# A change to a kernel

A Trainium2 kernel in Tile. Each change is traced through the code before it is run; then its result is given, and at the end why.

## The inputs

From the reference program:

~~~python
D_MODEL = 1024
BATCH = 1
SEQ = 1024
DEPTH = 1
CHUNK = 64
N_META = 16
Q_BLOCK = 128
D_CONV = 512
CONV_WIDTH = 31
N_HEADS = 8
QK_NOPE = 64
QK_ROPE = 32
V_HEAD = 64
D_ATTN = N_HEADS * V_HEAD
Q_LORA = 384
KV_LORA = 256
ROPE_THETA = 10000.0
D_MIX = D_CONV + D_ATTN
D_IN = 2 * D_CONV + Q_LORA + KV_LORA + QK_ROPE
D_FF = 2816
FFN_CONV_WIDTH = 3
EPS = 1e-6
NEG = -1e30
kernel_name = 'hymba_conformer_mla_convffn_block'
_first_inputs = setup_inputs
_narrow_inputs = setup_inputs
~~~

The reference program's inputs, by name, type and shape:

~~~text
x: float32 [1, 1024, 1024]
meta_tokens: float32 [16, 1024]
mix_norm_g: float32 [1, 1024]
w_in: float32 [1, 1024, 1696]
q_norm_g: float32 [1, 384]
w_uq: float32 [1, 384, 768]
kv_norm_g: float32 [1, 256]
w_ukv: float32 [1, 256, 1024]
conv_w: float32 [1, 31, 512]
conv_b: float32 [1, 512]
conv_ln_g: float32 [1, 512]
conv_ln_b: float32 [1, 512]
conv_out_g: float32 [1, 512]
attn_out_g: float32 [1, 512]
w_out: float32 [1, 1024, 1024]
ffn_norm_g: float32 [1, 1024]
w_ffn_up: float32 [1, 1024, 5632]
ffn_conv_w: float32 [1, 3, 5632]
ffn_conv_b: float32 [1, 5632]
w_ffn_down: float32 [1, 2816, 1024]
final_norm_g: float32 [1024]
~~~

## The kernel

This version passes the check below. Parts that the changes do not touch are left out, as marked.

~~~python
from contextlib import ExitStack
import numpy as np
import concourse.bass as bass
import concourse.tile as tile
from concourse import mybir
from concourse.masks import make_identity
from concourse._compat import with_exitstack
F32 = mybir.dt.float32
F32R = mybir.dt.float32r
I32 = mybir.dt.int32
AF = mybir.ActivationFunctionType
ALU = mybir.AluOpType
AX = mybir.AxisListType
PSUM = bass.MemoryType.PSUM
DRAM = bass.MemoryType.DRAM
P = 128
D = 1024
SEQ = 1024
NMETA = 16
T = NMETA + SEQ
TP = T + 16
Q0 = 14
NQ = T - Q0
CHUNK = 64
DC = 512
NTAP = 31
H = 8
DN = 64
DR = 32
DV = 64
QL = 384
KL = 256
FF = 2816
NFF = FF // P
EPS = 1e-6
NEG = -(2.0 ** 100)
SCALE = float((DN + DR) ** -0.5)
ROPE_THETA = 10000.0
NPAGES = 43
KT = [(0, 80)] + [(80 + 128 * i, 128) for i in range(7)] + [(976, 80)]
KG = [(0, 3), (3, 6), (6, 9)]
QT = [(16 + 128 * j, 128) for j in range(8)]
BLK = [(14, 336), (336, 720), (720, 1040)]
UNITS = [
    [(14, 336), (336, 720), (720, 1040)],
    [(80, 560), (560, 1040)],
    [(208, 620), (620, 1040)],
    [(336, 720), (720, 1040)],
    [(464, 720), (720, 1040)],
    [(592, 1040)],
    [(720, 1040)],
    [(848, 1040)],
    [(912, 1040)],
]
UCH = [(0, 342), (342, 684), (684, 1026)]
def mask_rows():
    pos = np.arange(TP)
    chunk = np.where(pos < NMETA, 0, 1 + (pos - NMETA) // CHUNK)
    real = pos < T
    qrows, krows = [], []
    for c in range(16):
        qrows.append(chunk == c)
        krows.append(chunk == c + 1)
    for qc, kc in (((3,), (4, 5)), ((9,), (10, 11)), ((14, 15), (16,))):
        qrows.append(np.isin(chunk, qc))
        krows.append(np.isin(chunk, kc))
    qm = np.where(np.array(qrows) & real, np.float32(NEG), np.float32(0)).astype(np.float32)
    km = (np.array(krows + [np.ones(TP, bool)]) & real).astype(np.float32)
    return qm, km
NMASK = 19
RM = DN + DR + NMASK
def rope_tables():
    inv_freq = (1.0 / (np.float32(ROPE_THETA) ** (np.arange(0, DR, 2, dtype=np.float32) / np.float32(DR)))).astype(np.float32)
    ang = np.arange(TP, dtype=np.float32)[:, None] * inv_freq[None, :]
    return np.cos(ang).astype(np.float32), np.sin(ang).astype(np.float32)
@with_exitstack
def block_kernel(ctx: ExitStack, tc: tile.TileContext, a: dict, out: bass.AP):
    nc = tc.nc
    V, S, G, PE, SY = nc.vector, nc.scalar, nc.gpsimd, nc.tensor, nc.sync
    cpool = ctx.enter_context(tc.tile_pool(name="consts", bufs=1))
    pages = ctx.enter_context(tc.tile_pool(name="pages", bufs=NPAGES))
    tiny = ctx.enter_context(tc.tile_pool(name="tiny", bufs=16))
    psum = ctx.enter_context(tc.tile_pool(name="psum", bufs=8, space=PSUM))
    dram = ctx.enter_context(tc.tile_pool(name="dram", bufs=1, space=DRAM))
    front = ExitStack()
    small = front.enter_context(tc.tile_pool(name="small", bufs=2))
    make = ExitStack()
    early = make.enter_context(tc.tile_pool(name="early", bufs=3))
    prob = []
    back = []
    cnt = [0]
    def nm(s):
        cnt[0] += 1
        return f"{s}_{cnt[0]}"
    def page(name, shape, dt=F32):
        return pages.tile(shape, dt, name=nm(name), tag="pg")
    def aux(name, shape, dt=F32):
        if not back:
            return page(name, shape, dt)
        return back[0].tile(shape, dt, name=nm(name), tag="aux")
    def halfpage(name, shape):
        return small.tile(shape, F32, name=nm(name), tag="half", bufs=1)
    def ea(name, tag, shape):
        return early.tile(shape, F32, name=nm(name), tag=tag)
    def pb(name, tag, shape, dt=F32):
        return prob[0].tile(shape, dt, name=nm(name), tag=tag, bufs=3 if tag == "p32" else 4)
    def ti(name, n=16):
        return tiny.tile([P, n], F32, name=nm(name), tag="ti")
    def bank(name):
        return psum.tile([P, 512], F32, name=nm(name), tag="b")
    def f(x):
        return x.bitcast(F32)
    ident = cpool.tile([P, P], F32, name="ident")
    make_identity(nc, ident)
    cosq = cpool.tile([P, 9, 16], F32, name="cosq")
    mixT = cpool.tile([P, 8], F32, name="mixT")
    sinq = cpool.tile([P, 9, 16], F32, name="sinq")
    krall = early.tile([P, 9, 2, 16], F32, name="krall", bufs=1)
    G.memset(krall, 0.0)
    latT = cpool.tile([P, 5], F32, name="latT")
    outT = cpool.tile([P, 8], F32, name="outT")
    convw = cpool.tile([P, 4, NTAP + 1], F32, name="convw")
    convc = cpool.tile([P, 4, 15], F32, name="convc")
    ffnw = cpool.tile([P, 2 * NFF, 4], F32, name="ffnw")
    def transpose(dst, src, n):
        PE.transpose(out=dst, in_=src, identity=ident[:n, :n])
    def mm3(ps, terms, first=True, last=True):
        n = len(terms)
        for i, (wh, wl, xh, xl) in enumerate(terms):
            PE.matmul(ps, lhsT=wh, rhs=xh, start=(first and i == 0), stop=False)
            PE.matmul(ps, lhsT=wh, rhs=xl, start=False, stop=False)
            PE.matmul(ps, lhsT=wl, rhs=xh, start=False, stop=(last and i == n - 1))
    def split_ps(hi, lo, ps):
        S.activation(hi, ps, AF.Copy)
        V.tensor_tensor(lo, ps, f(hi), ALU.subtract)
    epst = cpool.tile([P, 1], F32, name="epst")
    G.memset(epst, EPS)
    def rsqrt(r, ss, scale, w, n=P, eps=EPS, root=False, eng=V):
        v, t = ti("v", w)[:n], ti("t", w)[:n]
        if root:
            S.activation(t, ss, AF.Sqrt, scale=scale, bias=epst[:n])
            V.reciprocal(r, t)
        else:
            i = ti("i", w)[:n]
            V.tensor_scalar(v, ss, scale, eps, ALU.mult, ALU.add)
            V.tensor_scalar(i.bitcast(I32), v.bitcast(I32), 1, None, ALU.logical_shift_right)
            V.tensor_scalar(r.bitcast(I32), i.bitcast(I32), -1, 0x5F3759DF, ALU.mult, ALU.add)
        eng.tensor_scalar(v, ss, -0.5 * scale, -0.5 * eps, ALU.mult, ALU.add)
        for _ in range(1 if root else 3):
            if w == 1:
                V.scalar_tensor_tensor(t, r, r, v, ALU.mult, ALU.mult)
            else:
                eng.tensor_tensor(t, r, r, ALU.mult)
                eng.tensor_tensor(t, t, v, ALU.mult)
            if eng is V:
                V.scalar_tensor_tensor(r, t, 1.5, r, ALU.add, ALU.mult)
            else:
                eng.tensor_scalar(t, t, 1.5, None, ALU.add)
                eng.tensor_tensor(r, t, r, ALU.mult)
    w_in_k = a["w_in"].rearrange("(k p) c -> p k c", p=P)
    queue, ready = [], {}
    def want(key, src, shape):
        queue.append((key, src, shape))
    for m in range(4):
        want(("g", m), a["w_ag"][4 + m], [P, 8, P])
        want(("a", m), a["w_ag"][m], [P, 8, P])
    for k0 in (0, 3, 6):
        kk = min(3, 8 - k0)
        want(("kv", k0), w_in_k[:, k0:k0 + kk, 2 * DC + QL:], [P, kk, KL + DR])
    for k0 in (0, 2, 4, 6):
        want(("cq", k0), w_in_k[:, k0:k0 + 2, 2 * DC:2 * DC + QL], [P, 2, QL])
        want("uqr", a["w_uqr"].rearrange("(k p) c -> p k c", p=P), [P, 3, 256])
    uqn = a["w_uqn"].rearrange("(k p) c -> p k c", p=P)
    want(("uqn", 0), uqn[:, :, :256], [P, 3, 256])
    want("uk", a["w_uk"].rearrange("(k p) c -> p k c", p=P), [P, 2, 512])
    want(("uqn", 1), uqn[:, :, 256:], [P, 3, 256])
    want("uv", a["w_uv"].rearrange("(k p) c -> p k c", p=P), [P, 2, 512])
    for k in range(8):
        want(("out", k), a["w_out"][k * P:(k + 1) * P], [P, D])
    for i in range(NFF):
        want(("up", i), a["w_up"][i], [P, 8, P])
        want(("up", NFF + i), a["w_up"][NFF + i], [P, 8, P])
    for half in range(2):
        for k in range(NFF):
            want(("down", half, k), a["w_down"][k * P:(k + 1) * P], [P, D])
    at = {key: i for i, (key, _, _) in enumerate(queue)}
    loaded, issued, raws = [0], [0], {}
    def load(upto):
        while loaded[0] < min(upto, len(queue)):
            key, src, shape = queue[loaded[0]]
            loaded[0] += 1
            raws[key] = aux("raw", shape)
            SY.dma_start(out=raws[key], in_=src)
    def fetch(upto, eng=None):
        while issued[0] < min(upto, len(queue)):
            key, src, shape = queue[issued[0]]
            issued[0] += 1
            load(issued[0])
            raw = raws.pop(key)
            new = aux if key == ("up", 2 * NFF - 1) else page
            wh, wl = new("wh", shape, F32R), new("wl", shape, F32R)
            if key[0] == "out":
                V.tensor_scalar(raw, raw, outT[:, key[1]:key[1] + 1], None, ALU.mult)
            if eng is None:
                S.activation(wh, raw, AF.Copy)
            else:
                eng.tensor_copy(wh, raw)
            G.tensor_tensor(wl, raw, f(wh), ALU.subtract)
            ready[key] = (wh, wl)
    def weight(key, ahead=3):
        fetch(at[key] + 1 + ahead)
        return ready[key]
    def load_x(i):
        pos, n = KT[i]
        xt = page("xt", [P, D])
        if i == 0:
            SY.dma_start(out=xt[:NMETA], in_=a["meta_tokens"])
            SY.dma_start(out=xt[NMETA:80], in_=a["x"][0:64])
        elif i == 8:
            G.memset(xt[64:80], 0.0)
            SY.dma_start(out=xt[:64], in_=a["x"][960:1024])
        else:
            SY.dma_start(out=xt, in_=a["x"][pos - NMETA:pos - NMETA + n])
        return xt
    ACH = [(0, 336), (336, 720), (720, 1040)]
    accs = []
    def glu(m, c, u, ahead=3):
        gh, gl = weight(("g", m), ahead)
        ah, al = weight(("a", m), ahead)
        c0, c1 = ACH[c]
        w = c1 - c0
        pg_ = bank("pg")
        mm3(pg_[:, :w], [(gh[:, k], gl[:, k], nH[k][:, c0:c1], nL[k][:, c0:c1]) for k in range(8)])
        sg = ea("sg", "sg", [P, w])
        S.activation(sg, pg_[:, :w], AF.Sigmoid)
        pa = bank("pa")
        mm3(pa[:, :w], [(ah[:, k], al[:, k], nH[k][:, c0:c1], nL[k][:, c0:c1]) for k in range(8)])
        return V.tensor_tensor(u[:, 16 + c0:16 + c1], pa[:, :w], sg, ALU.mult).ins
    def glu_page():
        u = page("u", [P, TP])
        G.memset(u[:, :16], 0.0)
        return u
    def conv31(m, u):
        acc = page("acc", [P, NQ])
        accs.append(acc)
        n = NQ // 2
        even, odd = u[:, 0:TP:2], u[:, 1:TP:2]
        y0, y1 = acc[:, 0:NQ:2], acc[:, 1:NQ:2]
        d = halfpage("d", [P, TP // 2 - 1])
        V.tensor_scalar(y1, odd[:, 15:15 + n], convw[:, m, 30:31], convw[:, m, 31:32], ALU.mult, ALU.add)
        for k in range(15):
            V.scalar_tensor_tensor(y1, odd[:, k:k + n], convc[:, m, k:k + 1], y1, ALU.mult, ALU.add)
        V.tensor_tensor(d, even[:, 1:], odd[:, :TP // 2 - 1], ALU.subtract)
        V.tensor_tensor(even, even, odd, ALU.subtract)
        for k in range(16):
            V.scalar_tensor_tensor(y0, even[:, k:k + n], convw[:, m, 2 * k:2 * k + 1], y0 if k else y1, ALU.mult, ALU.add)
        for k in range(15):
            V.scalar_tensor_tensor(y1, d[:, k:k + n], convw[:, m, 2 * k + 1:2 * k + 2], y1, ALU.mult, ALU.add)
    nH, nL = [], []
    us = []
# ... lines 261 to 263 left out
    SY.dma_start(out=mixT, in_=a["mix_norm_gT"])
# ... lines 265 to 268 left out
    def stats_x(g):
        ss, xns = ti("ss", 3), []
        stats[g] = ss, xns
        if g == 2:
            G.memset(ss, 1.0)
        for j, i in enumerate(range(*KG[g])):
            n = KT[i][1]
            xn = page("xn", [P, D])
            xns.append(xn)
            S.activation(xn[:n], x_tiles[i][:n], AF.Square, accum_out=ss[:n, j:j + 1])
            yield
    stats = {}
    def norm_x(g):
        ss, xns = stats[g]
        r = ti("r", 3)
        rsqrt(r, ss, 1.0 / D, 3, root=(g == 1))
        for j, i in enumerate(range(*KG[g])):
            n = KT[i][1]
            V.tensor_scalar(xns[j][:n], x_tiles[i][:n], r[:n, j:j + 1], None, ALU.mult)
        return xns
    def norm_each(g):
        xns = []
        for i in range(*KG[g]):
            n = KT[i][1]
            xn, ss, r = page("xn", [P, D]), ti("ss", 1), ti("r", 1)
            S.activation(xn[:n], x_tiles[i][:n], AF.Square, accum_out=ss[:n])
            rsqrt(r[:n], ss[:n], 1.0 / D, 1, n, root=True)
            V.tensor_scalar(xn[:n], x_tiles[i][:n], r[:n], None, ALU.mult)
            xns.append(xn)
        return xns
# ... lines 299 to 321 left out
        for _ in stats_x(1):
# ... lines 323 to 326 left out
        for _ in range(2):
# ... lines 328 to 335 left out
    SY.dma_start(out=convw, in_=a["conv_wb"])
    SY.dma_start(out=cosq, in_=a["cos"].rearrange("(i p) c -> p i c", p=P))
    SY.dma_start(out=sinq, in_=a["sin"].rearrange("(i p) c -> p i c", p=P))
    SY.dma_start(out=latT, in_=a["lat_gT"])
    SY.dma_start(out=outT, in_=a["out_gT"])
    SY.dma_start(out=ffnw, in_=a["ffn_conv_wb"])
# ... lines 342 to 352 left out
    def glu3(c):
        if c == 0:
            us.append(glu_page())
        glu(3, c, us[-1])
        if c == 2:
            conv31(3, us[-1])
    def rope(dst, ps, i, n, g):
        ta = ea("ropea", "ta", [P, g, 2, 16])
        tb = ea("ropeb", "tb", [P, g, 2, 16])
        cb = cosq[:n, i, :].unsqueeze(1).unsqueeze(1).broadcast_to([n, g, 2, 16])
        sb = sinq[:n, i, :].unsqueeze(1).broadcast_to([n, g, 16])
        V.tensor_tensor(ta[:n], ps, cb, ALU.mult)
        V.tensor_tensor(tb[:n, :, 0, :], ps[:, :, 1, :], sb, ALU.mult)
        V.tensor_tensor(tb[:n, :, 1, :], ps[:, :, 0, :], sb, ALU.mult)
        G.tensor_tensor(dst[:, :, 0, :], ta[:n, :, 0, :], tb[:n, :, 0, :], ALU.subtract)
        G.tensor_tensor(dst[:, :, 1, :], ta[:n, :, 1, :], tb[:n, :, 1, :], ALU.add)
    class Latent:
        def __init__(self, name, width, step, extra):
            self.name, self.width, self.step, self.extra = name, width, step, extra
            self.tot = width + extra
            self.cH, self.cL = [], []
            self.work = {}
# ... lines 375 to 441 left out
    def rot_multiply(g, odd):
        rts = []
        wrh, wrl = weight("uqr", 4)
        for i in range(*KG[g]):
            pos, n = KT[i]
            ps = bank("pr")
            mm3(ps[:n, :256], [(cqH[k][:, pos:pos + n], cqL[k][:, pos:pos + n], wrh[:, k], wrl[:, k]) for k in range(3)])
            rt = ea("rt", "odd" if odd else "even", [P, 256])
            rope(rt[:n].rearrange("p (g x c) -> p g x c", g=H, x=2), ps[:n, :256].rearrange("p (g x c) -> p g x c", g=H, x=2), i, n, H)
            rts.append(rt)
        return rts
# ... lines 453 to 466 left out
    def rot(g, odd):
        rts[g] = rot_multiply(g, odd)
# ... lines 469 to 476 left out
    for i, step in enumerate(steps):
# ... lines 478 to 480 left out
    qmask_d = dram.tile([NMASK, TP], F32, name="qmask_d")
    kmask_d = dram.tile([NMASK + 1, TP], F32, name="kmask_d")
    SY.dma_start(out=qmask_d, in_=a["qmask"])
    SY.dma_start(out=kmask_d, in_=a["kmask"])
    qh_d = dram.tile([H, DN + DR, T], F32, name="qh_d")
    ql_d = dram.tile([H, DN + DR, T], F32, name="ql_d")
    kh_d = dram.tile([H, DN, TP], F32, name="kh_d")
    kl_d = dram.tile([H, DN, TP], F32, name="kl_d")
    krh_d = dram.tile([DR, TP], F32, name="krh_d")
    krl_d = dram.tile([DR, TP], F32, name="krl_d")
    SY.dma_start(out=krh_d, in_=f(kvH[2]))
    SY.dma_start(out=krl_d, in_=f(kvL[2]))
    mix_a_pages, mix_b_pages = {}, {}
    def mix_page(pages_, t, name):
        j = t // 2
        if j not in pages_:
            pages_[j] = page(name, [P, 2, DC] if t < 8 else [2, 1, DC])
        return pages_[j]
    def mixa(t):
        return mix_page(mix_a_pages, t, "mixa")[:P if t < 8 else 2, t % 2]
    def mixb(t):
        return mix_page(mix_b_pages, t, "mixb")[:P if t < 8 else 2, t % 2]
    first = []
# ... lines 504 to 517 left out
        SY.dma_start(out=f(kh)[DN:DN + DR], in_=krh_d)
        SY.dma_start(out=f(qh)[DN + DR:RM, Q0:T], in_=qmask_d[:, Q0:T])
        SY.dma_start(out=f(kh)[DN + DR:RM + 1], in_=kmask_d)
# ... lines 521 to 527 left out
        SY.dma_start(out=f(kl)[DN:], in_=krl_d)
        return qh, ql, kh, kl
    def spill_rotary():
        for h in range(2, H):
            q, r0 = h // 4, slice((h % 4) * DR, (h % 4 + 1) * DR)
            SY.dma_start(out=qh_d[h, DN:, Q0:T], in_=f(rqH[q])[r0, Q0:T])
            SY.dma_start(out=ql_d[h, DN:, Q0:T], in_=f(rqL[q])[r0, Q0:T])
    anchor = [None]
    def max_pass(tiles):
# ... lines 537 to 555 left out
        pt = bank("mt")
        PE.transpose(out=pt[:9, :P], in_=m, identity=ident)
        mr = small.tile([9, P], F32R, name=nm("mr"), tag="mr")
        S.activation(mr, pt[:9, :P], AF.Copy, scale=-1.0)
        SY.dma_start(out=f(qh)[RM:RM + 1, 16:T], in_=f(mr)[:8])
        shifts.append(SY.dma_start(out=f(qh)[RM:RM + 1, Q0:16], in_=f(mr)[8:9, :2]).ins)
    stream = [(h, i, c0, c1) for h in range(H) for i in range(9) for c0, c1 in UNITS[i]]
    LAST = (2, 5, 8)
    accb, oTs, probs = {}, {}, {}
    def score(u):
        h, i, c0, c1 = u
# ... lines 567 to 569 left out
        R = DN + DR
        ps = bank("st")
# ... lines 572 to 586 left out
    PLV = [4, 4, 4, 3, 3, 2, 2, 2]
    def weigh(u):
        h, i, c0, c1 = u
# ... lines 590 to 593 left out
        for b, (lo, hi) in enumerate(BLK):
# ... lines 595 to 604 left out
            if i == LAST[b]:
                if b == 0:
                    oTs[h] = page("oT", [DV + 1, TP])
                S.activation(oTs[h][:, lo:hi], accb[h, b][:DV + 1, :hi - lo], AF.Copy)
    def collect(h):
        oT = oTs.pop(h)
        for t0, t1 in ((0, 4), (4, 8), (8, 9)):
            pt = bank("ot")
            pv = pt.rearrange("p (t d) -> p t d", d=P)
            for t in range(t0, t1):
                q, n = (16 + 128 * t, P) if t < 8 else (Q0, 2)
                transpose(pv[:n, t - t0, :DV + 1], oT[:, q:q + n], DV + 1)
            n = P if t0 < 8 else 2
            rc = ti("rc", 4)
            V.reciprocal(rc[:n, :t1 - t0], pv[:n, :t1 - t0, DV])
            for t in range(t0, t1, 2):
                m = min(2, t1 - t)
                dst = mix_page(mix_b_pages, t, "mixb")[:n, :m, h * DV:(h + 1) * DV]
                V.tensor_tensor(dst, pv[:n, t - t0:t - t0 + m, :DV], rc[:n, t - t0:t - t0 + m].unsqueeze(2).broadcast_to([n, m, DV]), ALU.mult)
    def pair(pr):
        for kind in ((1, 0) if pr == 0 else (0, 1)):
            if kind == 0:
                wh, wl = weight(("uqn", pr // 2), 1)
                o = (pr % 2) * P
                terms = [(wh[:, k, o:o + P], wl[:, k, o:o + P], cqH[k], cqL[k]) for k in range(3)]
                chunks = [(14, 356), (356, 698), (698, 1040)]
            else:
                wh, wl = weight("uk", 1)
                o = pr * P
                terms = [(wh[:, k, o:o + P], wl[:, k, o:o + P], kvH[k], kvL[k]) for k in range(2)]
                chunks = [(0, 352), (352, 704), (704, 1056)]
            sh, sl = page("sh", [P, TP], F32R), page("sl", [P, TP], F32R)
            for c0, c1 in chunks:
                ps = bank("pq")
                mm3(ps[:, :c1 - c0], [(w0, w1, xh[:, c0:c1], xl[:, c0:c1]) for w0, w1, xh, xl in terms])
                split_ps(sh[:, c0:c1], sl[:, c0:c1], ps[:, :c1 - c0])
                yield
            if pr == 0:
                first.insert(0, (sh, sl))
            elif pr == 3:
                late.append((kind, sh, sl))
            else:
                spill(pr, kind, sh, sl)
    late, shifts = [], []
    def spill(pr, kind, sh, sl):
        for j in range(2):
            h, rows = 2 * pr + j, slice(j * DN, (j + 1) * DN)
            if kind == 0:
                SY.dma_start(out=qh_d[h, :DN, Q0:T], in_=f(sh)[rows, Q0:T])
                SY.dma_start(out=ql_d[h, :DN, Q0:T], in_=f(sl)[rows, Q0:T])
            else:
                SY.dma_start(out=kh_d[h], in_=f(sh)[rows])
                SY.dma_start(out=kl_d[h], in_=f(sl)[rows])
    order = [8, 0, 1, 2, 3, 4, 5, 6, 7]
    def conv_branch():
        lng = page("lng", [P, D])
        SY.dma_start(out=lng[:, :DC], in_=a["conv_ln_g"].partition_broadcast(P))
        SY.dma_start(out=lng[:, DC:], in_=a["conv_ln_b"].partition_broadcast(P))
        mv, rv = ti("mv", 18), ti("rv", 9)
        mvv = mv.rearrange("p (t c) -> p t c", c=2)
        G.memset(mv, 1.0)
        for t in order:
            q, n = (2 + 128 * t, P) if t < 8 else (0, 2)
            y = mixa(t)
            pt = bank("ut")
            for c in range(4):
                transpose(pt[:n, c * P:(c + 1) * P], accs[c][:, q:q + n], P)
            st = ti("st", 6)
            V.bn_stats(st[:n], pt[:n])
            V.bn_aggr(mvv[:n, t], st[:n])
            V.scalar_tensor_tensor(y, pt[:n], mvv[:n, t, 0:1], lng[:n, :DC], ALU.subtract, ALU.mult)
            yield
        rsqrt(rv, mvv[:, :, 1], 1.0, 9)
        yield
        for t in order:
            n = P if t < 8 else 2
            y = mixa(t)
            V.scalar_tensor_tensor(y, y, rv[:n, t:t + 1], lng[:n, DC:], ALU.mult, ALU.add)
            th = page("th", [P, DC])
            S.activation(th[:n], y, AF.Tanh, scale=0.5)
            V.scalar_tensor_tensor(y, th[:n], 1.0, y, ALU.add, ALU.mult)
            yield
    h_d = dram.tile([SEQ, D], F32, name="h_d")
    KP = [(0, 3), (3, 6), (6, 8)]
    n2H, n2L = [None] * 3, [None] * 3
    def mix_part(t, g, mH, mL):
        n = P if t < 8 else 2
        y = (mixb if g else mixa)(t)
        pt = bank("mt")
        pv = pt.rearrange("p (k c) -> p k c", c=P)
        for k in range(4):
            transpose(pv[:, k, :n], y[:, k * P:(k + 1) * P], n)
        ks = slice(4 * g, 4 * g + 4)
        if t == 8:
            split_ps(mH[:, ks, :n], mH[:, ks, LOW:LOW + n], pv[:, :, :n])
        else:
            split_ps(mH[:, ks], mL[:, ks], pv)
    mixes = {}
    LOW = 32
    ra, rb = ti("ra", 9), ti("rb", 9)
    def branch_norm(r, mix, eps):
        ss = ti("ss", 9)
        G.memset(ss, 1.0)
        for t in order:
            n = P if t < 8 else 2
            j = halfpage("junk", [P, DC])
            S.activation(j[:n], mix(t), AF.Square, accum_out=ss[:n, t:t + 1])
        rsqrt(r, ss, 1.0 / DC, 9, eps=eps)
    def mix_a(t):
        mH = page("mH", [P, 8, P], F32R)
        if t == 8:
            G.memset(f(mH), 0.0)
            mL = None
        else:
            mL = page("mL", [P, 8, P], F32R)
        mixes[t] = (mH, mL)
        mix_part(t, 0, mH, mL)
    def mix_b(t):
        mix_part(t, 1, *mixes[t])
    def up_row(m):
        return aux("row", [P, NQ])
    def up_mm(m, row, c):
        held = 18 + (m if m < NFF else m - NFF + 1) + 2 * (m < 2 * NFF - 1)
        wh, wl = weight(("up", m), max(m == NFF - 1, min(3, (NPAGES - held) // 2)))
        c0, c1 = UCH[c]
        ps = bank("up")
        mm3(ps[:, :342], [(wh[:, k], wl[:, k], n2H[c][k // 3][:, k % 3], n2L[c][k // 3][:, k % 3]) for k in range(8)])
        S.activation(row[:, c0:c1], ps[:, :342], AF.Copy)
    def up_all(m):
        row = up_row(m)
        for c in range(3):
            up_mm(m, row, c)
        return row
    def project(t, g):
        mH, mL = mixes[t]
        pss = [bank("po") for _ in range(2)]
        for hf in range(2):
            cs = slice(hf * 512, hf * 512 + 512)
            ws = [weight(("out", k), 0) for k in range(4 * g, 4 * g + 4)]
            if t < 8:
                mm3(pss[hf], [(mH[:, 4 * g + k], mL[:, 4 * g + k], wh[:, cs], wl[:, cs]) for k, (wh, wl) in enumerate(ws)])
            else:
                for k, w in enumerate(ws):
                    for j in range(2):
                        PE.matmul(pss[hf], lhsT=mH[:, 4 * g + k], rhs=w[j][:, cs], start=(k + j == 0), stop=(k == 3 and j == 1))
        return pss
    def residual(t):
        q, n = (2 + 128 * t, P) if t < 8 else (0, 2)
        ht = aux("ht", [P, D])
        if t < 8:
            SY.dma_start(out=ht, in_=a["x"][t * P:(t + 1) * P])
        else:
            SY.dma_start(out=ht[:2], in_=a["meta_tokens"][14:16])
        return t, q, n, ht
    def add_branch(t, q, n, ht, pss, r):
        for hf in range(2):
            cs = slice(hf * 512, hf * 512 + 512)
            V.scalar_tensor_tensor(ht[:n, cs], pss[hf][:n], r[:n, t:t + 1], ht[:n, cs], ALU.mult, ALU.add)
            if t == 8:
                lo = page("lo", [n, 512])
                S.activation(lo, pss[hf][LOW:LOW + n], AF.Copy)
                V.scalar_tensor_tensor(ht[:n, cs], lo, r[:n, t:t + 1], ht[:n, cs], ALU.mult, ALU.add)
    def ffn_norm(t, q, n, ht):
        if t < 8:
            SY.dma_start(out=h_d[t * P:(t + 1) * P], in_=ht)
        n2 = aux("n2", [P, D])
        ss, r = ti("ss", 1), ti("r", 1)
        S.activation(n2[:n], ht[:n], AF.Square, accum_out=ss[:n])
        rsqrt(r[:n], ss[:n], 1.0 / D, 1, n)
        V.scalar_tensor_tensor(n2[:n], ht[:n], r[:n], ffng[:n], ALU.mult, ALU.mult)
        return q, n, n2
    def spread(q, n, n2):
        for g, (k0, k1) in enumerate(KP):
            pt = bank("nt")
            pv = pt.rearrange("p (k c) -> p k c", c=P)
            for k in range(k0, k1):
                transpose(pv[:, k - k0, :n], n2[:n, k * P:(k + 1) * P], n)
            for c, (c0, c1) in enumerate(UCH):
                b0, b1 = max(c0, q), min(c1, q + n)
                if b0 >= b1:
                    continue
                if n2H[c] is None:
                    n2H[c], n2L[c] = [None] * 3, [None] * 3
                if n2H[c][g] is None:
                    n2H[c][g] = page("n2H", [P, k1 - k0, 342], F32R)
                    n2L[c][g] = page("n2L", [P, k1 - k0, 342], F32R)
                split_ps(n2H[c][g][:, :, b0 - c0:b1 - c0], n2L[c][g][:, :, b0 - c0:b1 - c0], pv[:, :k1 - k0, b0 - q:b1 - q])
    slots = {}
    for j, _ in enumerate(pair(0)):
        if j == 4:
            rot_transpose(2, rts[2])
    slots[0], slots[1] = load_head(0), load_head(1)
    spill_rotary()
    for _ in pair(1):
        pass
    fill = max_pass(slots[0])
    for pr in (2, 3):
        for j, _ in enumerate(pair(pr)):
            next(fill, None)
            if pr == 3 and j % 2 == 0:
                next(fill, None)
    wvh, wvl = weight("uv", 0)
    vH, vL = [], []
    for i in range(9):
        if i == 3:
            next(fill, None)
        pos, n = KT[i]
        j = i % 2
# ... lines 813 to 821 left out
        G.memset(f(l_)[:, j, :, DV:], 0.0)
        ps = bank("pv")
        mm3(ps[:n], [(kvH[k][:, pos:pos + n], kvL[k][:, pos:pos + n], wvh[:, k], wvl[:, k]) for k in range(2)])
        pv = ps[:n].rearrange("p (h d) -> p h d", h=H)
        split_ps(h_[:n, j, :, :DV], l_[:n, j, :, :DV], pv)
    for _ in fill:
        pass
    make.close()
    prob.append(front.enter_context(tc.tile_pool(name="prob", bufs=4)))
    LAG = 4
    side = conv_branch()
    SIDE = [10 + 3 * i for i in range(10)] + [40 + 4 * i for i in range(10)]
    fill = iter(())
    for g in range(len(stream) + LAG):
        if g < len(stream):
            u = stream[g]
            h = u[0]
            if g == 0 or stream[g - 1][0] != h:
                if g == 0:
                    with tc.issue_after(shifts[0]):
                        for kind, sh, sl in late:
                            spill(3, kind, sh, sl)
                        slots[2] = load_head(2)
                elif h + 2 < H:
                    slots[h + 2] = load_head(h + 2)
                fill = max_pass(slots[h + 1]) if h + 1 < H else iter(())
                if h >= 5:
                    fetch(at[("out", 0)] + (2, 5, 8)[h - 5], V)
            score(u)
            next(fill, None)
            next(fill, None)
            if g in SIDE:
                with tc.issue_after(anchor[0]):
                    next(side, None)
        if g >= LAG:
            u = stream[g - LAG]
            weigh(u)
            if g - LAG + 1 == len(stream):
                for _ in side:
                    pass
                front_half = []
                for t in (8, 0):
                    mix_a(t)
                    front_half.append((residual(t), project(t, 0)))
                branch_norm(ra, mixa, 4 * EPS)
            if g - LAG + 1 == len(stream) or stream[g - LAG + 1][0] != u[0]:
                slots.pop(u[0])
                collect(u[0])
    branch_norm(rb, mixb, EPS)
    front.close()
    back.append(ctx.enter_context(tc.tile_pool(name="aux", bufs=6)))
    ffng = page("ffng", [P, D])
    SY.dma_start(out=ffng, in_=a["ffn_norm_g"].partition_broadcast(P))
    mix_b(8)
    mix_b(0)
    prev = []
    for j, t in enumerate(order):
        if j == 7:
            fetch(at["up", 0] + 2)
        if j + 2 < 9:
            mix_a(order[j + 2])
            mix_b(order[j + 2])
        cur, pss = front_half.pop(0) if j < 2 else (residual(t), project(t, 0))
        add_branch(*cur, pss, ra)
        pss = project(t, 1)
        mixes.pop(t)
        add_branch(*cur, pss, rb)
        prev.append(cur)
        if len(prev) > 2:
            spread(*ffn_norm(*prev.pop(0)))
    while len(prev) > 1:
        spread(*ffn_norm(*prev.pop(0)))
    last = ffn_norm(*prev[0])
    rows = {0: up_row(0), NFF: up_row(NFF)}
    for m, c in ((0, 0), (0, 1), (NFF, 0)):
        up_mm(m, rows[m], c)
    spread(*last)
    for m, c in ((0, 2), (NFF, 1), (NFF, 2)):
        up_mm(m, rows[m], c)
    def conv3(m, row):
        tg = page("tg", [P, SEQ]) if m < NFF else aux("tv", [P, SEQ])
        V.tensor_scalar(tg, row[:, 2:2 + SEQ], ffnw[:, m, 2:3], ffnw[:, m, 3:4], ALU.mult, ALU.add)
        V.scalar_tensor_tensor(tg, row[:, 1:1 + SEQ], ffnw[:, m, 1:2], tg, ALU.mult, ALU.add)
        V.scalar_tensor_tensor(tg, row[:, 0:SEQ], ffnw[:, m, 0:1], tg, ALU.mult, ALU.add)
        return tg
    gated = []
    for i in range(NFF):
        tg = conv3(i, rows.get(i) or up_all(i))
        S.activation(tg, tg, AF.Silu)
        tv = conv3(NFF + i, rows.get(NFF + i) or up_all(NFF + i))
        V.tensor_tensor(tg, tg, tv, ALU.mult)
        gated.append(tg)
    fg = page("fg", [P, D])
    SY.dma_start(out=fg, in_=a["final_norm_g"].partition_broadcast(P))
    gps = {}
    def gate_split(half, k):
        gp = page("gp", [P, 2, 512], F32R)
        src = gated[k][:, half * 512:half * 512 + 512]
        S.activation(gp[:, 0], src, AF.Copy)
        V.tensor_tensor(gp[:, 1], src, f(gp)[:, 0], ALU.subtract)
        gps[half, k] = gp
    dsteps = [(half, k) for half in range(2) for k in range(NFF)]
    for s in dsteps[:2]:
        gate_split(*s)
    def down(ps, half, t, c0, c1, k0, k1, first, last):
        ts_ = slice(t * P, (t + 1) * P)
        terms = []
        for k in range(k0, k1):
            (wh, wl), gp = ready["down", half, k], gps[half, k]
            terms.append((gp[:, 0, ts_], gp[:, 1, ts_], wh[:, c0:c1], wl[:, c0:c1]))
        mm3(ps[:, :c1 - c0], terms, first, last)
    ENDK = 4
    for half in range(2):
        accd = [bank("pd") for _ in range(8)]
        hts = []
        for k in range(NFF):
            weight(("down", half, k), 2)
            s = half * NFF + k
            if s + 2 < len(dsteps):
                gate_split(*dsteps[s + 2])
            if k < NFF - ENDK:
                for t in range(4):
                    for hf in range(2):
                        ends = half == 1 and t == 3 and hf == 1 and k == NFF - ENDK - 1
                        down(accd[2 * t + hf], half, t, hf * 512, hf * 512 + 512, k, k + 1, k == 0, ends)
            if k >= NFF - 8 and k % 2 == 0:
                r0 = (half * 4 + len(hts)) * P
                ht = page("hr", [P, D])
                SY.dma_start(out=ht, in_=h_d[r0:r0 + P])
                hts.append(ht)
        for t in range(4):
            r0 = (half * 4 + t) * P
            ht, o = hts[t], page("o", [P, D])
            ss, r = ti("ss", 4), ti("r", 1)
            last = half == 1 and t == 3
            cuts = [(0, 512), (512, 768), (768, D)] if last else [(0, 512), (512, D)]
            if last:
                V.tensor_tensor(ht[:, 512:], accd[7], ht[:, 512:], ALU.add)
            for j, (c0, c1) in enumerate(cuts):
                own = last and j > 0
                ps = bank("pd") if own else accd[2 * t + j]
                down(ps, half, t, c0, c1, NFF - ENDK, NFF, own, True)
                V.tensor_tensor(ht[:, c0:c1], ps[:, :c1 - c0], ht[:, c0:c1], ALU.add)
                S.activation(o[:, c0:c1], ht[:, c0:c1], AF.Square, accum_out=ss[:, j:j + 1])
            for j in range(1, len(cuts)):
                V.tensor_tensor(ss[:, :1], ss[:, :1], ss[:, j:j + 1], ALU.add)
            rsqrt(r, ss[:, :1], 1.0 / D, 1, root=True)
            for c0 in (0, 512):
                cs = slice(c0, c0 + 512)
                V.scalar_tensor_tensor(o[:, cs], ht[:, cs], r, fg[:, cs], ALU.mult, ALU.mult)
                SY.dma_start(out=out[r0:r0 + P, cs], in_=o[:, cs])
def lay_out(i):
    c = np.ascontiguousarray
    g = {k: np.asarray(v) for k, v in i.items()}
    w_in = g["w_in"][0]
    r = {
        "x": c(g["x"][0]), "meta_tokens": c(g["meta_tokens"]), "w_in": c(w_in),
        "w_ag": c(w_in[:, :2 * DC].reshape(8, P, 8, P).transpose(2, 1, 0, 3)),
        "w_out": c(g["w_out"][0]), "w_down": c(g["w_ffn_down"][0]),
        "w_up": c(g["w_ffn_up"][0].reshape(8, P, 2 * NFF, P).transpose(2, 1, 0, 3)),
    }
    for n in ("conv_ln_g", "conv_ln_b", "ffn_norm_g"):
# ... lines 984 to 996 left out
    fw = np.concatenate([g["ffn_conv_w"][0], g["ffn_conv_b"]], axis=0)
    r["ffn_conv_wb"] = c(fw.reshape(4, 2 * NFF, P).transpose(2, 1, 0))
    cos, sin = rope_tables()
    ct, st = np.zeros((9, P, 16), np.float32), np.zeros((9, P, 16), np.float32)
# ... lines 1001 to 1005 left out
def kernel(**inputs):
    import concourse.bacc as bacc
    from concourse.bass_utils import run_bass_kernel_spmd
    arrays = lay_out(inputs)
    nc = bacc.Bacc("TRN2", target_bir_lowering=False, num_devices=1)
    aps = {k: nc.dram_tensor(k, v.shape, mybir.dt.from_np(v.dtype), kind="ExternalInput").ap() for k, v in arrays.items()}
    out = nc.dram_tensor("out", (SEQ, D), F32, kind="ExternalOutput").ap()
    with tile.TileContext(nc, schedule_with_timeline_sim=True) as tc:
        block_kernel(tc, aps, out)
    r = run_bass_kernel_spmd(nc, [arrays], core_ids=[0])
    return r.results[0]["out"].reshape(1, SEQ, D)
~~~

## The check

Each version is built for the chip and then run in the instruction-level simulator with its race detector on. The run must end, and the outputs must be finite and agree with the reference within bounds. A version can fail by a data race, a semaphore race, a deadlock, NaN or inf, wrong values, a read of memory that it has not written, or a refusal by the build. The simulator fills memory that was never written with NaN and refuses most reads of bytes that still belong to an earlier tile. Tile gives a tile its slot at its first write; tiles of one tag take their slots in the order in which the code first writes them, while other ready work may be reordered; a deadlock over slots is found when the kernel is built. The race detector takes semaphore waits and drains, with what follows from them, as order. Queue order serves between TensorE's matmuls and transposes, except in the row-tile case below; on another engine it does not order a compute instruction's write after an earlier compute instruction's read, whatever the distance. It also counts as data races, when nothing orders them, two engines on one PSUM bank and 32-partition quadrant, reads included; two matmuls from different row tiles of one tiling mode into one bank and quadrant; and two Pool instructions in which different Q7 cores both read or both write the same 16 partitions, the cores being counted from each operand's start partition. A wait on an engine's compute instruction covers its earlier compute instructions. Most reads of SBUF or PSUM bytes last written under another tensor's name are refused, padding included.

## Change 1, to the kernel above

~~~diff
--- before.py
+++ after.py
@@ -52,7 +52,8 @@
     [(848, 1040)],
     [(912, 1040)],
 ]
-UCH = [(0, 342), (342, 684), (684, 1026)]
+SCH = [(0, 258), (258, 514)]
+HALF = 514
 def mask_rows():
     pos = np.arange(TP)
     chunk = np.where(pos < NMETA, 0, 1 + (pos - NMETA) // CHUNK)
@@ -177,9 +178,6 @@
     want("uv", a["w_uv"].rearrange("(k p) c -> p k c", p=P), [P, 2, 512])
     for k in range(8):
         want(("out", k), a["w_out"][k * P:(k + 1) * P], [P, D])
-    for i in range(NFF):
-        want(("up", i), a["w_up"][i], [P, 8, P])
-        want(("up", NFF + i), a["w_up"][NFF + i], [P, 8, P])
     for half in range(2):
         for k in range(NFF):
             want(("down", half, k), a["w_down"][k * P:(k + 1) * P], [P, D])
@@ -197,8 +195,7 @@
             issued[0] += 1
             load(issued[0])
             raw = raws.pop(key)
-            new = aux if key == ("up", 2 * NFF - 1) else page
-            wh, wl = new("wh", shape, F32R), new("wl", shape, F32R)
+            wh, wl = page("wh", shape, F32R), page("wl", shape, F32R)
             if key[0] == "out":
                 V.tensor_scalar(raw, raw, outT[:, key[1]:key[1] + 1], None, ALU.mult)
             if eng is None:
@@ -685,20 +682,20 @@
             V.scalar_tensor_tensor(y, th[:n], 1.0, y, ALU.add, ALU.mult)
             yield
     h_d = dram.tile([SEQ, D], F32, name="h_d")
-    KP = [(0, 3), (3, 6), (6, 8)]
-    n2H, n2L = [None] * 3, [None] * 3
-    def mix_part(t, g, mH, mL):
+    def mix_part(t, g):
         n = P if t < 8 else 2
         y = (mixb if g else mixa)(t)
+        m = page("mx", [P, 2, 4, P], F32R)
+        mixes[t, g] = m
         pt = bank("mt")
         pv = pt.rearrange("p (k c) -> p k c", c=P)
         for k in range(4):
             transpose(pv[:, k, :n], y[:, k * P:(k + 1) * P], n)
-        ks = slice(4 * g, 4 * g + 4)
         if t == 8:
-            split_ps(mH[:, ks, :n], mH[:, ks, LOW:LOW + n], pv[:, :, :n])
+            G.memset(f(m)[:, 0], 0.0)
+            split_ps(m[:, 0, :, :n], m[:, 0, :, LOW:LOW + n], pv[:, :, :n])
         else:
-            split_ps(mH[:, ks], mL[:, ks], pv)
+            split_ps(m[:, 0], m[:, 1], pv)
     mixes = {}
     LOW = 32
     ra, rb = ti("ra", 9), ti("rb", 9)
@@ -710,43 +707,110 @@
             j = halfpage("junk", [P, DC])
             S.activation(j[:n], mix(t), AF.Square, accum_out=ss[:n, t:t + 1])
         rsqrt(r, ss, 1.0 / DC, 9, eps=eps)
-    def mix_a(t):
-        mH = page("mH", [P, 8, P], F32R)
-        if t == 8:
-            G.memset(f(mH), 0.0)
-            mL = None
-        else:
-            mL = page("mL", [P, 8, P], F32R)
-        mixes[t] = (mH, mL)
-        mix_part(t, 0, mH, mL)
-    def mix_b(t):
-        mix_part(t, 1, *mixes[t])
-    def up_row(m):
-        return aux("row", [P, NQ])
-    def up_mm(m, row, c):
-        held = 18 + (m if m < NFF else m - NFF + 1) + 2 * (m < 2 * NFF - 1)
-        wh, wl = weight(("up", m), max(m == NFF - 1, min(3, (NPAGES - held) // 2)))
-        c0, c1 = UCH[c]
-        ps = bank("up")
-        mm3(ps[:, :342], [(wh[:, k], wl[:, k], n2H[c][k // 3][:, k % 3], n2L[c][k // 3][:, k % 3]) for k in range(8)])
-        S.activation(row[:, c0:c1], ps[:, :342], AF.Copy)
-    def up_all(m):
-        row = up_row(m)
-        for c in range(3):
-            up_mm(m, row, c)
-        return row
+    xs, bf = {}, {}
+    zero = cpool.tile([P, 4, 2], F32, name="zero")
+    G.memset(zero, 0.0)
+    def operand(c, name):
+        if (c, name) not in xs:
+            w = SCH[c][1] - SCH[c][0]
+            xs[c, name] = page("x" + name + "h", [P, 4, w], F32R), page("x" + name + "l", [P, 4, w], F32R)
+        return xs[c, name]
+    def put(c, name, cols, src):
+        h, l = operand(c, name)
+        split_ps(h[:, :, cols], l[:, :, cols], src)
+    def spread_first(c, o, n, pvs):
+        cols = slice(o, o + n)
+        if c not in bf:
+            w = SCH[c][1] - SCH[c][0]
+            bf[c] = [page("bf", [P, 4, w]) for _ in range(2)]
+        for g, name in enumerate(("B11", "B21")):
+            put(c, name, cols, pvs[g])
+            S.activation(bf[c][g][:, :, cols], pvs[g], AF.Copy)
+    def spread_second(c, o, n, b12, b22):
+        cols = slice(o, o + n)
+        b11, b21 = (b[:, :, cols] for b in bf[c])
+        ta, tb = page("ta", [P, 2, 4, P]), page("tb", [P, 2, 4, P])
+        t1, t2, t3, t4 = (x[:, j, :, :n] for x in (ta, tb) for j in range(2))
+        V.tensor_tensor(t1, b12, b11, ALU.subtract)
+        V.tensor_tensor(t2, b22, t1, ALU.subtract)
+        put(c, "B22", cols, b22)
+        G.tensor_tensor(t3, t2, b11, ALU.subtract)
+        G.tensor_tensor(t4, b21, t2, ALU.subtract)
+        for name, x in (("T1", t1), ("T2", t2), ("T3", t3), ("T4", t4)):
+            put(c, name, cols, x)
+    def load_up(m):
+        raw = aux("raw", [P, 8, P])
+        SY.dma_start(out=raw, in_=a["w_up"][m])
+        return raw
+    def up_weights(i, raws_):
+        ra_, rb_ = raws_
+        a11, a12, a21, a22 = ra_[:, 0:4], ra_[:, 4:8], rb_[:, 0:4], rb_[:, 4:8]
+        sa, sb = page("sa", [P, 2, 4, P]), page("sb", [P, 2, 4, P])
+        s1, s2, s3, s4 = sa[:, 0], sa[:, 1], sb[:, 0], sb[:, 1]
+        W = {}
+        def make(name, src):
+            W[name] = page("uw", [P, 2, 4, P], F32R)
+            split_ps(W[name][:, 0], W[name][:, 1], src)
+        make("A11", a11)
+        yield W
+        V.tensor_tensor(s3, a11, a21, ALU.subtract)
+        make("S3", s3)
+        yield W
+        V.tensor_tensor(s1, a21, a22, ALU.add)
+        make("S1", s1)
+        yield W
+        V.tensor_tensor(s2, s1, a11, ALU.subtract)
+        make("S2", s2)
+        yield W
+        make("A12", a12)
+        yield W
+        make("A22", a22)
+        yield W
+        V.tensor_tensor(s4, a12, s2, ALU.subtract)
+        make("S4", s4)
+        yield W
+    def up_pair(W, rows, c, step):
+        w = SCH[c][1] - SCH[c][0]
+        o1 = SCH[c][0]
+        skip = 2 if c == 0 else 0
+        o2 = HALF + (0 if c == 0 else 256)
+        first, second = slice(o1, o1 + w), slice(o2, o2 + 256)
+        b1, b2, b3, b4 = (bank("up") for _ in range(4))
+        tmp = page("tmp", [P, 3, 258])
+        p1, u2, u3 = (tmp[:, j, :w] for j in range(3))
+        def product(ps, wn, xn, fresh):
+            (xh, xl), wt = xs[c, xn], W[wn]
+            for k in range(4):
+                for wj, x in ((0, xh), (0, xl), (1, xh)):
+                    PE.matmul(ps[:, :w], lhsT=wt[:, wj, k], rhs=x[:, k], start=(fresh and k == 0 and wj == 0 and x is xh),
+                              stop=(k == 3 and wj == 1), skip_group_check=True)
+            step()
+        product(b1, "A11", "B11", True)
+        S.activation(p1, b1[:, :w], AF.Copy)
+        product(b3, "S3", "T3", True)
+        product(b4, "S1", "T1", True)
+        product(b1, "S2", "T2", False)
+        S.activation(u2, b1[:, :w], AF.Copy)
+        V.tensor_tensor(u3, b3[:, :w], u2, ALU.add)
+        V.tensor_tensor(rows[1][:, second], b4[:, skip:w], u3[:, skip:], ALU.add)
+        product(b2, "A12", "B21", True)
+        V.tensor_tensor(rows[0][:, first], b2[:, :w], p1, ALU.add)
+        product(b3, "A22", "T4", False)
+        V.tensor_tensor(rows[1][:, first], b3[:, :w], u2, ALU.add)
+        product(b4, "S4", "B22", False)
+        V.tensor_tensor(rows[0][:, second], b4[:, skip:w], u2[:, skip:], ALU.add)
     def project(t, g):
-        mH, mL = mixes[t]
+        m = mixes.pop((t, g))
         pss = [bank("po") for _ in range(2)]
         for hf in range(2):
             cs = slice(hf * 512, hf * 512 + 512)
             ws = [weight(("out", k), 0) for k in range(4 * g, 4 * g + 4)]
             if t < 8:
-                mm3(pss[hf], [(mH[:, 4 * g + k], mL[:, 4 * g + k], wh[:, cs], wl[:, cs]) for k, (wh, wl) in enumerate(ws)])
+                mm3(pss[hf], [(m[:, 0, k], m[:, 1, k], wh[:, cs], wl[:, cs]) for k, (wh, wl) in enumerate(ws)])
             else:
                 for k, w in enumerate(ws):
                     for j in range(2):
-                        PE.matmul(pss[hf], lhsT=mH[:, 4 * g + k], rhs=w[j][:, cs], start=(k + j == 0), stop=(k == 3 and j == 1))
+                        PE.matmul(pss[hf], lhsT=m[:, 0, k], rhs=w[j][:, cs], start=(k + j == 0), stop=(k == 3 and j == 1))
         return pss
     def residual(t):
         q, n = (2 + 128 * t, P) if t < 8 else (0, 2)
@@ -772,23 +836,22 @@
         S.activation(n2[:n], ht[:n], AF.Square, accum_out=ss[:n])
         rsqrt(r[:n], ss[:n], 1.0 / D, 1, n)
         V.scalar_tensor_tensor(n2[:n], ht[:n], r[:n], ffng[:n], ALU.mult, ALU.mult)
-        return q, n, n2
-    def spread(q, n, n2):
-        for g, (k0, k1) in enumerate(KP):
-            pt = bank("nt")
-            pv = pt.rearrange("p (k c) -> p k c", c=P)
-            for k in range(k0, k1):
-                transpose(pv[:, k - k0, :n], n2[:n, k * P:(k + 1) * P], n)
-            for c, (c0, c1) in enumerate(UCH):
-                b0, b1 = max(c0, q), min(c1, q + n)
-                if b0 >= b1:
-                    continue
-                if n2H[c] is None:
-                    n2H[c], n2L[c] = [None] * 3, [None] * 3
-                if n2H[c][g] is None:
-                    n2H[c][g] = page("n2H", [P, k1 - k0, 342], F32R)
-                    n2L[c][g] = page("n2L", [P, k1 - k0, 342], F32R)
-                split_ps(n2H[c][g][:, :, b0 - c0:b1 - c0], n2L[c][g][:, :, b0 - c0:b1 - c0], pv[:, :k1 - k0, b0 - q:b1 - q])
+        return t, q, n, n2
+    def spread(t, q, n, n2):
+        pvs = []
+        for g in range(2):
+            pv = bank("nt").rearrange("p (k c) -> p k c", c=P)
+            for k in range(4):
+                transpose(pv[:, k, :n], n2[:n, (4 * g + k) * P:(4 * g + k + 1) * P], n)
+            pvs.append(pv[:, :, :n])
+        if t == 8:
+            spread_first(0, 0, n, pvs)
+        elif t < 4:
+            spread_first(t // 2, (2, 130, 0, 128)[t], n, pvs)
+        else:
+            spread_second((t - 4) // 2, (2, 130, 0, 128)[t - 4], n, *pvs)
+            if t == 4:
+                spread_second(0, 0, 2, zero, zero)
     slots = {}
     for j, _ in enumerate(pair(0)):
         if j == 4:
@@ -861,7 +924,7 @@
                     pass
                 front_half = []
                 for t in (8, 0):
-                    mix_a(t)
+                    mix_part(t, 0)
                     front_half.append((residual(t), project(t, 0)))
                 branch_norm(ra, mixa, 4 * EPS)
             if g - LAG + 1 == len(stream) or stream[g - LAG + 1][0] != u[0]:
@@ -872,51 +935,71 @@
     back.append(ctx.enter_context(tc.tile_pool(name="aux", bufs=6)))
     ffng = page("ffng", [P, D])
     SY.dma_start(out=ffng, in_=a["ffn_norm_g"].partition_broadcast(P))
-    mix_b(8)
-    mix_b(0)
-    prev = []
+    mix_part(8, 1)
+    mix_part(0, 1)
+    prev, firsts = [], {}
+    def first_branch(t):
+        cur, pss = front_half.pop(0) if front_half else (residual(t), project(t, 0))
+        add_branch(*cur, pss, ra)
+        firsts[t] = cur
+    raws_up = {}
+    done_a = 0
     for j, t in enumerate(order):
-        if j == 7:
-            fetch(at["up", 0] + 2)
+        while done_a < min(9, j + 4):
+            if done_a > 1:
+                mix_part(order[done_a], 0)
+            first_branch(order[done_a])
+            done_a += 1
         if j + 2 < 9:
-            mix_a(order[j + 2])
-            mix_b(order[j + 2])
-        cur, pss = front_half.pop(0) if j < 2 else (residual(t), project(t, 0))
-        add_branch(*cur, pss, ra)
-        pss = project(t, 1)
-        mixes.pop(t)
-        add_branch(*cur, pss, rb)
+            mix_part(order[j + 2], 1)
+        cur = firsts.pop(t)
+        add_branch(*cur, project(t, 1), rb)
         prev.append(cur)
         if len(prev) > 2:
             spread(*ffn_norm(*prev.pop(0)))
-    while len(prev) > 1:
+    raws_up[0] = load_up(0), load_up(NFF)
+    while prev:
         spread(*ffn_norm(*prev.pop(0)))
-    last = ffn_norm(*prev[0])
-    rows = {0: up_row(0), NFF: up_row(NFF)}
-    for m, c in ((0, 0), (0, 1), (NFF, 0)):
-        up_mm(m, rows[m], c)
-    spread(*last)
-    for m, c in ((0, 2), (NFF, 1), (NFF, 2)):
-        up_mm(m, rows[m], c)
     def conv3(m, row):
-        tg = page("tg", [P, SEQ]) if m < NFF else aux("tv", [P, SEQ])
-        V.tensor_scalar(tg, row[:, 2:2 + SEQ], ffnw[:, m, 2:3], ffnw[:, m, 3:4], ALU.mult, ALU.add)
+        tg = page("tg", [P, SEQ])
+        S.activation(tg, row[:, 2:2 + SEQ], AF.Identity, scale=ffnw[:, m, 2:3], bias=ffnw[:, m, 3:4])
         V.scalar_tensor_tensor(tg, row[:, 1:1 + SEQ], ffnw[:, m, 1:2], tg, ALU.mult, ALU.add)
         V.scalar_tensor_tensor(tg, row[:, 0:SEQ], ffnw[:, m, 0:1], tg, ALU.mult, ALU.add)
         return tg
-    gated = []
+    gated_d = dram.tile([NFF, P, SEQ], F32, name="gated_d")
+    def start_pair(i):
+        if i < NFF and i not in raws_up:
+            raws_up[i] = load_up(i), load_up(NFF + i)
+        return up_weights(i, raws_up.pop(i)) if i < NFF else iter(())
+    W = None
+    for W in start_pair(0):
+        pass
     for i in range(NFF):
-        tg = conv3(i, rows.get(i) or up_all(i))
+        ahead = start_pair(i + 1)
+        rows = [page("row", [P, NQ]) for _ in range(2)]
+        up_pair(W, rows, 0, lambda: None)
+        nxt = []
+        def step():
+            for w_ in ahead:
+                nxt.append(w_)
+                break
+        up_pair(W, rows, 1, step)
+        for w_ in ahead:
+            nxt.append(w_)
+        if nxt:
+            W = nxt[-1]
+        tg = conv3(i, rows[0])
         S.activation(tg, tg, AF.Silu)
-        tv = conv3(NFF + i, rows.get(NFF + i) or up_all(NFF + i))
+        tv = conv3(NFF + i, rows[1])
         V.tensor_tensor(tg, tg, tv, ALU.mult)
-        gated.append(tg)
+        SY.dma_start(out=gated_d[i], in_=tg)
     fg = page("fg", [P, D])
     SY.dma_start(out=fg, in_=a["final_norm_g"].partition_broadcast(P))
     gps = {}
     def gate_split(half, k):
         gp = page("gp", [P, 2, 512], F32R)
-        src = gated[k][:, half * 512:half * 512 + 512]
+        src = page("gt", [P, 512])
+        SY.dma_start(out=src, in_=gated_d[k][:, half * 512:half * 512 + 512])
         S.activation(gp[:, 0], src, AF.Copy)
         V.tensor_tensor(gp[:, 1], src, f(gp)[:, 0], ALU.subtract)
         gps[half, k] = gp
~~~

### Trace

1. The diff, hunk by hunk.
   - Constants: `UCH` gives way to `SCH = [(0, 258), (258, 514)]` and `HALF = 514`.
   - Queue: the `up` keys leave `want`. `fetch` takes both halves from `page`.
   - `mix_part` writes one page `mx` [P,2,4,P] per (t, g).
   - The new helpers `operand`, `put`, `spread_first`, `spread_second`, `load_up`, `up_weights` and `up_pair` use tag "pg" (43 slots), tag "aux" (6 slots), const tile `zero` and four PSUM banks per `up_pair`.
   - `project` pops `mixes[t, g]`.
   - `spread` uses two banks and routes by t.
   - Main loop: `first_branch` runs ahead to `min(9, j + 4)`. Its `ht` comes from `residual`, hence from `aux`.
   - FFN loop: rows and both conv outputs are pages, `gated_d` is new DRAM, and `gate_split` reloads from it.

2. Column cover. Tile 8 gives columns 0..2 of c=0, t=0 gives 2..130, t=1 gives 130..258, and t=2,3 fill c=1 at 0 and 128. In the second half t=4,5 fill c=0 at 2 and 130, and t=6,7 fill c=1. The two missing columns of c=0 come from `spread_second(0, 0, 2, zero, zero)`. Outputs go to `first` (0..258, 258..514) and `second` (514..770, 770..1026) with `skip` 2 for c=0. All 1026 columns of each row are written once, so there is no unwritten read.

3. Algebra. T1 = B12-B11, T2 = B22-T1, T3 = T2-B11 = B22-B12, T4 = B21-T2. S3 = A11-A21, S1 = A21+A22, S2 = S1-A11, S4 = A12-S2. Bank b1 holds P1, then P1+S2·T2 = u2. b2+p1 is C11. u3 = S3·T3+u2, and b4+u3 is C22 while b4 holds S1·T1. b3 plus A22·T4 plus u2 is C21 (the sign of T4 matches the plus). b4 plus S4·B22 plus u2 is C12. This is the seven-product identity, and it closes.

4. PSUM reuse. Does `product(b1, "S2", "T2", False)` add to P1? Its first product used `start=True` on the same columns `:w`. The Trainium skill's PSUM page says that a matmul without the first flag adds where the bit is set, and that engine reads leave the bits alone. The read into `p1` lies between the two groups, and Tile's dependency tracking orders it against both. `start` is true only at k=0 with `x is xh` and wj=0, so once per fresh bank. Closed.

5. Operand legality. `t1` and `t2` on V take one PSUM input each (`b12` with `b11`, `b22` with `t1`). The G operations read `t2` and the SBUF copies `bf`, never PSUM. `zero` is written by `G.memset` under its own name before use. `bf[c]` columns are written by `spread_first`, which the order 8, 0, 1, ..., 7 puts ahead of every `spread_second`. Largest new page: [P,4,258] is 4128 bytes, under the 4224 of [P, TP]. `zero` adds 32 bytes, a small growth, and the aux slot does not grow (row left it). Closed.

6. Tile 8 in `mix_part`: only `m[:, 0]` is zeroed and only `m[:, 0, k]` is read by `project` when t is 8. The other half is neither written nor read there.

7. Page slots in the FFN loop. Is 43 exceeded? The operands are 7 names × 2 halves × 2 chunks = 28. W has 7. During c=1 each `step()` comes after the last use of one old W page, and the new pages are made in the same order A11, S3, S1, S2, A12, A22, S4, so W stays at 7. Adding 2 rows, 1 tmp, `sa` and `sb` makes 40. In the conv part: 28 + 7 + 2 + 2 = 39. It fits in 43.

8. Aux slots in the FFN loop: two raws per pair. The raws of pair i+1 are first written after all reads of pair i's raws in code order, as `up_weights` of pair i is exhausted by `for w_ in ahead`. At most 2 plus leftovers are needed. Closed.

9. Aux slots in the mix loop. The pool is `tile_pool(name="aux", bufs=6)`. Write index 0..8 for the position in `order`. Indices 0 and 1 (tiles 8 and 0) call `residual` before `back` is filled, so their `ht` are pages. Indices 2 to 8 take aux slots. An `ht` is last read inside `ffn_norm`, in `V.scalar_tensor_tensor(n2[:n], ht[:n], ...)`.
   - j=0: `done_a` goes to 4; aux ht 2, 3.
   - j=1: ht 4 is added. `prev` = [0, 1].
   - j=2: ht 5 is added; `prev` = [0, 1, 2], index 0 is popped, n2 is written. Live aux: ht 2, 3, 4, 5 and n2 = 5.
   - j=3: ht 6 is added; index 1 is popped. Live: ht 2..6 and n2 = 6. Exactly full; ht 0 and 1 are pages. After `spread`, n2 is free.
   - j=4: `min(9, 8)` = 8, so index 7 (tile 6) gets its ht, the sixth slot: ht 2..7 = 6. Then `prev` = [2, 3, 4] and index 2 is popped. `ffn_norm` calls `n2 = aux("n2", [P, D])`, whose first write is `S.activation(n2[:n], ht[:n], AF.Square, ...)`. This is a seventh tile.

10. Can anything free a slot before that write? ht 2 is still to be read by the STT that writes n2 itself. ht 3 and 4 wait in `prev` for later `ffn_norm` calls, and their n2 tiles come after this one within the same tag. ht 5, 6 and 7 still need their second `add_branch` and their own norm. The h_d store frees nothing while the norm reads remain. Could the scheduler write n2 before ht 7? Tiles of one tag are first written in code order, and ht 7's DMA in `residual` comes before n2 of index 2. So n2 waits on ht 2's release and ht 2's release waits on n2.

11. Could the count be overstated? Are the `out` raws in aux, or is ht 2 a page? The `out` weights are all fetched at h = 5, 6, 7, before `back` is filled, so they are in pages, and no other aux tile reduces the sum. Could `front_half` hold more than two entries? Its loop is `for t in (8, 0)`. Before the change the residual was made at its own j, so only three ht and one n2 were live. The new lookahead of three tiles adds three, giving seven. The count stands.

12. Remaining places. `gated_d[i]` is stored and read under one DRAM tile name, which Tile orders. The `fetch` of `down` still uses pages and aux as before. Left-out functions (`load_head`, `max_pass`, `score`, `weigh`) act before this point and use none of the aux slots, since `back` is empty then.

13. Weighing. The algebra, columns, banks and operands close. The one fault is the aux slot count: seven tiles live over six slots at j=4, on every schedule. A slot cycle is found when the kernel is built, ahead of any run. The forecast is a deadlock reported by the build.

Verdict before the run: it deadlocks (chance of passing: 4 in 100).

### Result

The version deadlocked.

~~~text
DeadlockException: Deadlock detected!
Tile n2_1329_6067 (needed by I-6070, InstActivation from kernel.py::836) is waiting for a slot of tag 'aux' of pool 'aux' (bufs=6); all of that tag's slots are held by ht_1257_5593, ht_1262_5631, ht_1273_5703, ht_1282_5777, ht_1305_5891, ht_1322_6000.
If the tiles on a line above must be live at the same time, raise bufs= for their tag or give some of them another tag.
  line 1096, in kernel: with tile.TileContext(nc, schedule_with_timeline_sim=True) as tc:
~~~

## Trying a fix

Steps 9 and 10 found it: the six named `ht` tiles hold every slot of `aux` (bufs=6), and `n2_1329_6067`, the seventh, waits at I-6070. A repair must take one tile off `aux`; `n2`, short-lived, can be a page and the lookahead stays.

~~~diff
--- before.py
+++ after.py
@@ -832,5 +832,5 @@
         if t < 8:
             SY.dma_start(out=h_d[t * P:(t + 1) * P], in_=ht)
-        n2 = aux("n2", [P, D])
+        n2 = page("n2", [P, D])
         ss, r = ti("ss", 1), ti("r", 1)
         S.activation(n2[:n], ht[:n], AF.Square, accum_out=ss[:n])
~~~

Only `ht` then stays on `aux` in the mix loop: indices 2 to 7 at j=4, then 3 to 8 at j=5, six each; the two raws come when only two `ht` remain. Pages peak near 36 of 43 in the first `spread_second`, `n2` included, and the FFN loop's 40 is untouched; 4096 bytes fit the slot. The risk left is a later fault hidden by this one, in the FFN loop or in accuracy. Chance of passing: 84 in 100.

The patched version passed the check.

The pass confirms that moving `n2` off `aux` ends the slot cycle and that no second fault lay behind it in the check; the patched version was not run on a chip. The patch cures the fault for the check. The lookahead of `first_branch` and the queue in `prev` stay as they are in change 1, at the price of a page for each `n2`. The sentence that a repair must take one tile off `aux` is too strict: the message also offers a larger `bufs` for the tag, which was not tried. The forecast's page peak near 36 is an estimate that the run does not print.

## Why change 1 failed

The deciding rule is that a tile needs a free slot of its tag at its first write, in code order; it comes from the stated check and the message. Before the change no `residual` was made ahead in this loop, so `aux` held fewer tiles than slots. In the patched version `n2` waits only for a page, so the oldest `ht` can be released.

On a chip. The build stops while the instructions are being ordered, so no program exists and nothing reaches a chip.

On a chip. The build stops while the instructions are being ordered, so no program exists and nothing reaches a chip.

The trace in hindsight. Steps 9 to 11 decided it, and they hold. Step 1 is too broad where it puts every `ht` of `first_branch` on `aux`: those of tiles 8 and 0 are pages, as step 9 says. The recount of j=0 to j=4 agrees, as do the four tiles live before the change and the 40 and 39 pages of the FFN loop. The result settles the doubt in step 11 about whether some `ht` or raw tile sat elsewhere: none of the six holders is a raw. The trace never summed the `pg` slots of the mix loop, with `bf`, `ta`, `tb` and `mx` added; the patched version adds `n2` to those pages and still builds.

To carry over. When a change makes a loop allocate tiles further ahead, count for each trip the tiles of that tag allocated early, those still queued for a later stage, and the output that the later stage must write before it frees its input, against `bufs`. Run the trips until the lookahead and the queue are both full of tiles of that tag: here the first two `ht` were pages, and the first four trips fitted.
